# A change to a kernel

A Trainium2 kernel in raw Bass. Each change is traced through the code before it is run; then its result is given, and at the end why.

## The inputs

From the reference program:

~~~python
D_MODEL = 2048
BATCH = 1
SEQ = 128
DEPTH = 1
DEC_BATCH = 1
DEC_SEQ = 256
PAST_LEN = 128
GRID_W = 64
N_HEADS = 16
N_KV_HEADS = 4
HEAD_DIM = D_MODEL // N_HEADS
Q_WIDTH = N_HEADS * HEAD_DIM
KV_WIDTH = N_KV_HEADS * HEAD_DIM
HY_WIDTH = D_MODEL // 2
HY_SHORT_K = 3
HY_EMB_DIM = 33
HY_FILTER_HIDDEN = 64
HY_FAST_DECAY = 0.3
HY_SLOW_DECAY = 1.5
HY_DECAY_TARGET = 1e-2
N_BRANCH = 2
IN_WIDTH = Q_WIDTH + 2 * KV_WIDTH + 3 * HY_WIDTH + N_BRANCH * D_MODEL
N_EXPERTS = 16
EXPERT_FF = D_MODEL // 2
CAPACITY_FACTOR = 2
Q_BLOCK = 128
ROPE_THETA = 10000.0
NORM_EPS = 1e-6
kernel_name = 'hybrid_diffusion_attn_hyena_ec_step'
~~~

The reference program's inputs, by name, type and shape:

~~~text
x_prompt: float32 [1, 128, 2048]
x_sample: float32 [1, 256, 2048]
cache_k_ctx: float32 [1, 1, 128, 4, 128]
cache_v_ctx: float32 [1, 1, 128, 4, 128]
c: float32 [1, 2048]
c_ctx: float32 [2048]
w_ada: float32 [1, 2048, 12288]
b_ada: float32 [1, 12288]
g_pre_mix: float32 [1, 2048]
g_post_mix: float32 [1, 2048]
g_pre_ffn: float32 [1, 2048]
g_post_ffn: float32 [1, 2048]
w_in: float32 [1, 2048, 10240]
q_norm_g: float32 [1, 128]
k_norm_g: float32 [1, 128]
w_attn_o: float32 [1, 2048, 2048]
hy_conv_w: float32 [1, 3, 3072]
hy_conv_b: float32 [1, 3072]
hy_f1_w: float32 [1, 33, 64]
hy_f1_b: float32 [1, 64]
hy_sin_freq: float32 [1, 64]
hy_f2_w: float32 [1, 64, 64]
hy_f2_b: float32 [1, 64]
hy_f3_w: float32 [1, 64, 2048]
hy_skip: float32 [1, 1024]
w_hy_o: float32 [1, 1024, 2048]
w_out: float32 [1, 2048, 2048]
w_router: float32 [1, 2048, 16]
w_exp_gate: float32 [1, 16, 2048, 1024]
w_exp_up: float32 [1, 16, 2048, 1024]
w_exp_down: float32 [1, 16, 1024, 2048]
~~~

## The kernel

This version passes the check below. Parts that the changes do not touch are left out, as marked.

~~~python
from contextlib import ExitStack
import math
import numpy as np
import concourse.bass as bass
from concourse import mybir
F32 = mybir.dt.float32
ALU = mybir.AluOpType
ACT = mybir.ActivationFunctionType
AX_X = mybir.AxisListType.X
ds = bass.ds
P = 128
D = 2048
KT = D // P
NC_ = 512
HK = 8
TC, TL = 128, 256
T = TC + TL
TH = T // 2
MT = T // P
SEG = ((0, TC), (TC, T))
NH, NKV, HD = 16, 4, 128
GRP = NH // NKV
KVW = NKV * HD
# ... lines 24 to 29 stand in the diff
CAPC, CAPL = 2 * TC // NE, 2 * TL // NE
# ... lines 31 to 46 left out
C_COND, C_BADA, C_GPRE1, C_GPOST1, C_GPRE2, C_GPOST2, C_CW, C_CB, C_SKIP = 0, 32, 128, 144, 160, 176, 192, 264, 288
N_COLS = 296
# ... lines 49 to 52 left out
def build(nc, x_prompt, x_sample, cache_k, cache_v, cols, w_ada, w_in, qk_g, w_attn_o, f1_w, f_vec, f2_w,
# ... lines 54 to 56 left out
    with ctx:
        def sb(name, n):
            return ctx.enter_context(nc.sbuf_tensor(name, [P, n], F32))
        def sem(name):
            return ctx.enter_context(nc.semaphore(name))
        def view(t, off, *dims):
            n = int(np.prod(dims))
            v = t[:, off:off + n]
            if len(dims) == 1:
                return v
            names = "abcd"[:len(dims)]
            return v.rearrange(f"p ({' '.join(names)}) -> p {' '.join(names)}",
                               **{k: d for k, d in zip(names[1:], dims[1:])})
        ring_t = sb("ring", 4 * HK * NC_)
        RA, RB, RC = sb("RA", MT * D), sb("RB", MT * D), sb("RC", MT * D)
        RE, RF, RG = sb("RE", 2 * MT * D), sb("RF", 3072), sb("RG", 2048)
        KC = sb("KC", N_COLS + N_TABS)
        MODS = sb("MODS", 192 + 64 + 64)
        SM = sb("SM", 184)
        XX = sb("XX", 3840)
        ring = view(ring_t, 0, 4, HK, NC_)
        wide = view(ring_t, 0, 4, KT, 2 * P)
# ... lines 79 to 82 left out
        col = KC[:, 0:N_COLS]
# ... lines 84 to 95 left out
        hT = view(RB, 0, KT, T)
# ... lines 97 to 104 left out
        mixT = view(RC, 0, KT, T)
# ... lines 106 to 112 left out
        fv = view(RE, 11776, 3)
# ... lines 114 to 120 stand in the diff
        qN = [view(t, off, 4, MT, HD) for t, off in q_at]
# ... lines 122 to 132 left out
        t_a, t_b = view(RF, 1536, NC_), view(RF, 2048, NC_)
# ... lines 134 to 139 stand in the diff
        early_w, late_w = [view(RC, 4096 + j * 512, HYH, P) for j in range(4)], \
# ... lines 141 to 153 left out
        acc_c = [view(RG, 0, NC_), view(RG, NC_, NC_)]
        acc_b = [view(RG, 3 * NC_, NC_), view(RF, 2048, NC_)]
# ... lines 156 to 177 left out
        smx = view(SM, 20, MT)
# ... lines 179 to 185 stand in the diff
        MODS_AT = 384
        def bank(b, n=512, off=0, p0=0, p1=P):
            return PS[p0:p1, b, off:off + n]
        landed = [sem(f"landed{j}") for j in range(4)]
        blocks_used = sem("blocks_used")
        hy_tile, qkv_tile, wo_tile = (sem(n) for n in ("hy_tile", "qkv_tile", "wo_tile"))
        unit, unit_read, unit_added, unit_weights, mixed = (
            sem(n) for n in ("unit", "unit_read", "unit_added", "unit_weights", "mixed"))
        piece_in = [sem(f"piece_in{j}") for j in range(12)]
        piece_used, gu_done, down_done = sem("piece_used"), sem("gu_done"), sem("down_done")
# ... lines 196 to 203 stand in the diff
        sumsq1, xn1, xn1_a = (sem(n) for n in ("sumsq1", "xn1", "xn1_a"))
        means, roots = sem("means"), sem("roots")
        tr1, tr1_v, tr1_a, f_rev0 = sem("tr1"), sem("tr1_v"), sem("tr1_a"), sem("f_rev0")
        f_mm, f_arg, f_sin, f_taps, f_tapmm = (sem(n) for n in ("f_mm", "f_arg", "f_sin", "f_taps", "f_tapmm"))
        f_sumdiff, f_dft, f_spec_a, f_spec_v = (sem(n) for n in ("f_sumdiff", "f_dft", "f_spec_a", "f_spec_v"))
        mod1_read, conv_free, conv_mid = sem("mod1_read"), sem("conv_free"), sem("conv_mid")
        u_ready, u_tr, u_cp, u_dft, z_ready, z_inv, yh_done = (
            sem(n) for n in ("u_ready", "u_tr", "u_cp", "u_dft", "z_ready", "z_inv", "yh_done"))
        qkv_raw, qk_done = sem("qkv_raw"), sem("qk_done")
# ... lines 213 to 218 left out
        sig_ready, forms = sem("sig_ready"), sem("forms")
        one_ready, ada_used, acc_ready = sem("one_ready"), sem("ada_used"), sem("acc_ready")
# ... lines 221 to 230 left out
        facc_zero, xe_st, sc_st, e_silu, e_h, e_htr, e_hT, e_yc, e_sc, e_acc = (
            sem(n) for n in ("facc_zero", "xe_st", "sc_st", "e_silu", "e_h", "e_htr", "e_hT", "e_yc", "e_sc",
                             "e_acc"))
# ... lines 234 to 260 stand in the diff
            if p_:
# ... lines 262 to 268 left out
        def unit_at(which, p, j):
            return HEAD_UNITS.index((which, p, j)) + 1
        def sum_at(which, p, c):
            return HEAD_SUMS.index((which, p, c)) + 1
        def by_unit(n):
            return N_GH <= n < N_GA and not from_ada(n)
        def last_unit(n):
# ... lines 276 to 286 stand in the diff
        def home_of(e, q):
# ... lines 288 to 302 left out
        def block(w, h, c):
            return w[h * HK * P:(h + 1) * HK * P, ds(c * NC_, NC_)].rearrange("(k p) n -> p k n", p=P)
        def columns_of(w, c, s):
            return w[:, c * NC_ + s * 2 * P:c * NC_ + (s + 1) * 2 * P].rearrange("(k p) n -> p k n", p=P)
        blk = ctx.enter_context(nc.Block())
        @blk.sync
        def _(sp):
# ... lines 310 to 334 left out
            sp.dma_start(first_b, rows_of_first(6, 8)).then_inc(first_in, 16)
            turn(2, [(w_ada, 0, 2), (w_ada, 1, 2), (w_ada, 0, 6), (w_ada, 1, 6)])
# ... lines 337 to 369 stand in the diff
                else:
                    sp.wait_ge(blocks_used, by_pe(n - 4))
            def half_block(n, w, h, c):
                slot_free(n)
                sp.dma_start(ring[:, n % 4], block(w, h, c)).then_inc(landed[n % 4], 16)
# ... lines 375 to 386 stand in the diff
                half_block(N_GH + 5 * c + 3, w_hy_o, 0, c)
# ... lines 388 to 484 left out
        def _(pe):
            mm, trp = nc.tensor.matmul, nc.tensor.transpose
# ... lines 487 to 507 left out
            def ada_sums(b, acc=acc_c, to=None):
                pe.wait_ge(acc_ready, b - 7)
                for j in range(4):
# ... lines 511 to 532 stand in the diff
                        w = first_a[:, k, :]
# ... lines 534 to 541 left out
            def tokens(n, b0, lhs, free, free_at, done, then):
# ... lines 543 to 655 left out
            for c in range(4):
                last = first_channels(c, HK + 4, KT)
# ... lines 658 to 671 stand in the diff
                last.then_inc(u_tr, 1)
# ... lines 673 to 705 left out
                last.then_inc(at_trq, 1)
# ... lines 707 to 721 stand in the diff
                elif p == 5:
# ... lines 723 to 726 left out
                    u_tokens(1, 1, 5)
# ... lines 728 to 733 stand in the diff
                elif p == 9:
# ... lines 735 to 737 left out
                    inverse(0)
                elif p < 13:
                    inverse(p - 9)
                elif p < 16:
                    pe.wait_ge(z_ready, p - 10)
                    u_spectrum(1, p - 13)
                elif p == 16:
                    pe.wait_ge(z_ready, 6)
# ... lines 746 to 751 stand in the diff
                    pe.wait_ge(yh_done, 8)
# ... lines 753 to 756 left out
                    keys(2, 5)
# ... lines 758 to 771 stand in the diff
                pe.wait_ge(at_qT, h + 1)
# ... lines 773 to 785 left out
            def attend(h):
# ... lines 787 to 792 left out
                for kt in range(3):
# ... lines 794 to 806 stand in the diff
                elif p > 0:
                    pe.wait_ge(unit_read, unit_at(which, p - 1, 6 - j))
            def weights_of(p):
                return early_w if p < 3 else late_w
            def gate_units(p, j0, j1):
                n, w = gate_at(p), weights_of(p)
                for j in range(j0, j1):
                    bank_read("gate", p, j)
                    b = H0[j % 2]
                    if j == 0:
                        block_in(n)
                        last = product(b, quarter(n, 0, 0), lambda k: hT[:, k, 0:TH], True)
# ... lines 819 to 837 stand in the diff
# ... lines 838 to 840 left out
                for j in range(j0, j1):
                    bank_read("proj", p, j)
                    b = H1[j % 2]
                    if j == 0:
                        block_in(n)
                        last = product(b, part(0, 0), lambda k: hyT[:, k, 0:TH], True, HYH)
# ... lines 847 to 853 stand in the diff
                    elif j == 4:
                        last = product(b, part(0, 1), lambda k: hyT[:, k, TH:T], False, HYH)
# ... lines 856 to 862 stand in the diff
# ... lines 863 to 915 left out
            def proj_pair(p):
# ... lines 917 to 923 left out
                product(b0, quarter(n, 0, 0), lambda k: head(k)[:, 0:TH], True).then_inc(p_unit, 1)
# ... lines 925 to 931 stand in the diff
                pe.wait_ge(p_added, 3 * p + 1)
                product(b1, lambda k: p_w1[:, k, :], lambda k: o_s1[:, k, :], True).then_inc(p_unit, 1)
# ... lines 934 to 1219 left out
        def _(act):
# ... lines 1221 to 1271 left out
            def middle_tap(i):
                for j in range(4):
                    if j < 3:
                        act.wait_ge(hy_tile, i * 3 + (j + 1))
                    else:
                        act.wait_ge(blocks_used, i * 2 + (4 * B_HY + 2))
# ... lines 1278 to 1287 stand in the diff
                A(uN[:, m, half * NC_:(half + 1) * NC_], bank(b), ACT.Copy).then_inc(u_cp, 1)
# ... lines 1289 to 1344 left out
                act.nop().then_inc(at_exp, 1)
# ... lines 1346 to 1368 stand in the diff
                A(mixT[:, 2 * p + 1, :], mixT[:, 2 * p + 1, :], ACT.Tanh, scale=0.5).then_inc(sig_ready, 1)
# ... lines 1370 to 1535 left out
        def _(pool):
# ... lines 1537 to 1553 left out
            def head_roots(i):
# ... lines 1555 to 1571 stand in the diff
                add_units("gate", p, 11)
# ... lines 1573 to 1631 left out
        def _(dve):
# ... lines 1633 to 1705 left out
            def ada_half(h, tiles, acc, k0=0, k1=HK):
                for k in range(k0, k1):
                    kk, w = h * HK + k, tiles(k)
                    for c in range(2):
                        if kk == 0:
                            last = ts_(acc[c], w, cond[:, kk, c:c + 1], None, ALU.mult)
                        else:
                            last = stt(out=acc[c], in0=w, scalar=cond[:, kk, c:c + 1], in1=acc[c],
                                       op0=ALU.mult, op1=ALU.add)
                    if k == HK - 1:
                        last.then_inc(ada_used, 1)
                    dve.drain()
# ... lines 1718 to 1721 left out
            filter_spectrum(11)
# ... lines 1723 to 1730 stand in the diff
                    w = col[:, ds(i * 4 + (C_CW + 48 * tap + j), 1)]
                    for lo, hi in SEG:
                        a, b = (lo + 1, hi) if tap == 0 else (lo, hi - 1)
                        o = -1 if tap == 0 else 1
                        last = stt(out=hyT[:, ds(i * 4 + j, 1), a:b].rearrange("p o t -> p (o t)"),
                                   in0=bank(j, b - a, a + o), scalar=w,
                                   in1=hyT[:, ds(i * 4 + j, 1), a:b].rearrange("p o t -> p (o t)"),
                                   op0=ALU.mult, op1=ALU.add)
                    if tap == 0:
                        dve.drain()
                last.then_inc(conv_free, 1)
            def outer_taps(i):
                for j in range(4):
                    outer_tap(i, j)
            def gated_input(half):
                a, b = HYT + 4 * half, 2 * HYT + 4 * half
                dve.drain()
                tt(hyT[:, b:b + 4, :], hyT[:, b:b + 4, :], hyT[:, a:a + 4, :], ALU.mult).then_inc(u_ready, 1)
            def ada_fold(acc):
# ... lines 1750 to 1790 stand in the diff
# ... lines 1791 to 1805 left out
            def hyena_out(n):
                dve.wait_ge(z_inv, n + 1)
                dve.drain()
                stt(out=tmp[:, 0:T], in0=hyT[:, 2 * HYT + n, :], scalar=col[:, C_SKIP + n:C_SKIP + n + 1],
                    in1=bank(5, T), op0=ALU.mult, op1=ALU.add)
                dve.drain()
                tt(hyT[:, n, :], tmp[:, 0:T], hyT[:, n, :], ALU.mult).then_inc(yh_done, 1)
# ... lines 1813 to 1856 left out
            def qk_norm(i, raw):
                qk_squares(i, raw)
# ... lines 1859 to 1893 stand in the diff
                V.reduce_max(mx[:, p, 0:1], bank(B_S[0], 384), AX_X)
# ... lines 1895 to 1918 left out
            def ada_beside_heads(k0, k1):
                for k in range(k0, k1):
# ... lines 1921 to 1927 left out
                    if k % 16 == 15:
                        ada_fold(acc_c)
# ... lines 1930 to 1936 stand in the diff
                if p > 0:
                    dve.wait_ge(unit, unit_at("proj", p - 1, 3))
                b = wide[:, n % 4]
                for h in range(2):
                    ks = slice(h * HYH, (h + 1) * HYH)
                    tt(w[h], b[:, ks, P:2 * P], b[:, ks, 0:P], ALU.subtract)
                dve.drain()
                for h in range(2):
                    ks = slice(HK + h * HYH, HK + (h + 1) * HYH)
                    last = tt(w[2 + h], b[:, ks, P:2 * P], w[h], ALU.subtract)
                last.then_inc(unit_weights, 1)
# ... lines 1948 to 1979 left out
            def head_forms(form):
# ... lines 1981 to 1991 left out
                if form == 4:
# ... lines 1993 to 1999 stand in the diff
                tt(b[:, 0:HK, P:2 * P], b[:, HK:KT, P:2 * P], b[:, 0:HK, P:2 * P], ALU.subtract)
                tt(w2, b[:, HK:KT, P:2 * P], w1, ALU.subtract).then_inc(unit_weights, 1)
# ... lines 2002 to 2017 left out
            def merge_attn(p, j):
# ... lines 2019 to 2026 left out
                tt(mixT[:, 2 * p + j, :], mixT[:, 2 * p + j, :], sig_a[j], ALU.add).then_inc(mixed, 1)
            def ada_steps(p, k0, k1):
# ... lines 2029 to 2045 stand in the diff
# ... lines 2046 to 2366 left out
        lo, hi = math.log(1e-2) / 1.5, math.log(1e-2) / 0.3
# ... lines 2368 to 2423 left out
~~~

## The check

Each version is built for the chip and then run in the instruction-level simulator with its race detector on. The run must end, and the outputs must be finite and agree with the reference within bounds. A version can fail by a data race, a semaphore race, a deadlock, NaN or inf, wrong values, a read of memory that it has not written, or a refusal by the build. The simulator fills memory that was never written with NaN and refuses most reads of bytes that still belong to an earlier tile.

## Change 1, to the kernel above

~~~diff
--- before.py
+++ after.py
@@ -24,6 +24,7 @@
 HYW = D // 2
 HYT = HYW // P
 HYH = HYT // 2
+PAIRS = range(2, 12)
 PAST = 128
 NE = 16
 FF = D // 2
@@ -114,7 +115,6 @@
         hyT = view(RE, 0, 3 * HYT, T)
         first_a, first_b = view(RC, 0, 6, NC_), view(RF, 0, 2, NC_)
         first_c = view(RE, 9216, 4, NC_)
-        ada8 = [view(RE, 5120, HK, NC_), view(RE, 1536, 6, NC_), view(RF, 1024, 2, NC_)]
         uN = view(RE, 9216, MT, HYW)
         kN, vN = view(RE, 3072, MT, KVW), view(RE, 4608, MT, KVW)
         q_at = ((RF, 0), (RE, 6144), (RE, 7680), (RE, 9216))
@@ -134,6 +134,10 @@
         gain_b = view(RF, 2560, 2, HD)
         sig_a, y_a = [view(RA, 5760, T), view(RE, 11776, T)], [view(XX, 3072, T), view(XX, 3456, T)]
         h_s1, h_s2, h_s4 = view(XX, 0, HK, TH), view(XX, 1536, HK, TH), view(RA, 4224, HK, TH)
+        f_s3, f_s4 = view(RC, 0, HK, TH), view(RC, 1536, HK, TH)
+        f_w1, f_w2 = view(RF, 0, HK, P), view(RF, 1024, HK, P)
+        y_f = [view(XX, 3072, 2, T), view(RE, 11264, 2, T)]
+        spare_f = [view(RE, 9216 + j * TH, TH) for j in range(3)]
         u_s1, u_s2, u_s4 = view(XX, 3072, HYH, TH), view(RE, 3072, HYH, TH), view(RE, 3840, HYH, TH)
         y_h = [view(RG, 1024, T), view(RE, 11776, T)]
         spare = [view(RE, 10752, TH), view(RE, 10944, TH), view(RA, 5760, TH)]
@@ -179,7 +183,7 @@
         m8 = view(SM, 12, 8)
         rstd_r, ss_r = view(SM, 48, MT), view(SM, 51, MT)
         PS = ctx.enter_context(nc.psum_tensor("PS", [P, 8, 512], F32))
-        H0, H1, B_Q0, B_Q, B_S, B_P, B_O = (3, 5), (4, 2), 5, 6, (0, 1), (0, 1), 6
+        HY_B, H0, H1, B_Q0, B_Q, B_S, B_P, B_O = ((4, 5), (2, 3)), (3, 5), (4, 2), 5, 6, (0, 1), (0, 1), 6
         B_T, B_TR1 = (0, 1, 6, 7), (4, 5, 7)
         B_DOWN = ((2, 3), (0, 1), (2, 3), (0, 1))
         A0, A1 = (3, 5), (4, 0)
@@ -196,8 +200,7 @@
         small_in, x_in, filt_in, f3_in, dec_in, dft_in, inv_in, qk_in, cache_in, xres_in, wr_in = (
             sem(n) for n in ("small_in", "x_in", "filt_in", "f3_in", "dec_in", "dft_in", "inv_in", "qk_in",
                              "cache_in", "xres_in", "wr_in"))
-        first_in, third_in, ada8_in, ada8_hi, hT_ready = (
-            sem(n) for n in ("first_in", "third_in", "ada8_in", "ada8_hi", "hT_ready"))
+        first_in, third_in, hT_ready = (sem(n) for n in ("first_in", "third_in", "hT_ready"))
         xs_in = [sem("xs_in0"), sem("xs_in1")]
         out_done = sem("out_done")
         cond_ready, rows_copied, cols_done = sem("cond_ready"), sem("rows_copied"), sem("cols_done")
@@ -234,27 +237,33 @@
         y_half = sem("y_half")
         sumsq4, diag2_ready, g2_bc, g2_used, y_ready = (
             sem(n) for n in ("sumsq4", "diag2_ready", "g2_bc", "g2_used", "y_ready"))
-        IN_GA = 5 * KT // 2
+        IN_HEADS = 3 * len(PAIRS)
+        IN_GA = IN_HEADS + 5 * KT // 2
         MEAN_QK, MEAN_OUT, MEAN_ROUTER, MEAN_Y = 1, 6, 9, 10
         B_HY = ADA_A // 2
         N_QKV = 4 * (B_HY + 6)
-        N_GH = N_QKV + 16
+        N_GH = N_QKV + 24
         N_GA = N_GH + 20
         N_WO = N_GA + 24
         N_EX = N_WO + 8
         def from_ada(n):
-            if n < 4 * B_HY or n >= N_WO:
-                return False
+            if N_QKV <= n < N_GH:
+                return n % 4 >= 2
             if N_GH <= n < N_GA:
                 return (n - N_GH) % 5 in (1, 4)
             if N_GA <= n < N_WO:
                 return (n - N_GA) % 3 == 2
-            return n % 4 >= 2 and not N_QKV <= n < N_QKV + 8
+            return False
+        def no_load(n):
+            return N_QKV + 16 <= n < N_GH and n % 4 >= 2
+        def arrived(n):
+            return 16 * (n // 4) + (0, 16, -16, -16)[n % 4] - (32 if n % 4 >= 2 and n >= N_GH else 0)
         def gate_at(p):
             return N_GH + 5 * (p // 2) + p % 2 * 2
         def hyo_at(p):
             return N_GH + 5 * (p // 2) + 3
-        HEAD_UNITS, HEAD_SUMS = [], []
+        HEAD_UNITS = [("hyena", s_, j) for s_ in PAIRS for j in range(7)]
+        HEAD_SUMS = [("hyena", s_, c_) for s_ in PAIRS for c_ in (11, 22, 12)]
         for p_ in range(KT // 2):
             HEAD_UNITS += [("gate", p_, j) for j in range(4 if p_ else 5)]
             HEAD_SUMS += [("gate", p_, 11)]
@@ -276,11 +285,11 @@
             c, r = (n - N_GH) // 5, (n - N_GH) % 5
             return unit_at("proj", 2 * c + 1, 6) if r == 3 else unit_at("gate", 2 * c + r // 2, 6)
         def by_pe(n):
-            return sum(not from_ada(i) and not by_unit(i) for i in range(n + 1))
+            return 4 * B_HY + 2 + sum(not from_ada(i) and not by_unit(i) for i in range(N_QKV, n + 1))
         def by_dve(n):
-            return sum(from_ada(i) for i in range(n + 1))
+            return 8 + sum(from_ada(i) and not no_load(i) for i in range(N_QKV, n + 1))
         def qkv_at(i):
-            return N_QKV + 2 * i + 2 * max(0, i - 4)
+            return N_QKV + 4 * i
         QKV_ORDER = (4, 5, 0, 1, 2, 3)
         RING, SUMS, ROWS, SELS, OUTS = [0, 1, 2, 3, 4, 5, 6, 7], [8, 9, 10], [11, 12, 13], [14, 15], [16]
         HOMES = RING + SUMS + ROWS + SELS + OUTS + RING + SUMS + ROWS + SELS + RING + ROWS + RING + ROWS + RING + ROWS[:1] + RING
@@ -337,33 +346,46 @@
             sp.wait_ge(f_tapmm, 4 * MT)
             sp.dma_start(first_c, rows_of_first(8, 12)).then_inc(third_in, 16)
             turn(3, [(w_ada, 0, 3), (w_ada, 1, 3), (w_ada, 0, 7), (w_ada, 1, 7)])
-            def rows_of_ada8(k0, k1):
-                return w_ada[k0 * P:k1 * P, 8 * NC_:9 * NC_].rearrange("(k p) n -> p k n", p=P)
-            sp.wait_ge(f_dft, 12)
-            sp.dma_start(ada8[0], rows_of_ada8(0, 8)).then_inc(ada8_in, 16)
             sp.wait_ge(blocks_used, 4 * B_HY - 2)
             sp.dma_start(ring[:, 1, 0:4, :], rows_of_first(12, 16)).then_inc(landed[1], 16)
-            sp.dma_start(ada8[1], rows_of_ada8(8, 14)).then_inc(ada8_hi, 16)
-            sp.dma_start(ada8[2], rows_of_ada8(14, 16)).then_inc(ada8_hi, 16)
-            sp.wait_ge(blocks_used, 4 * B_HY - 3)
-            sp.dma_start(ring[:, 0], block(w_in, 0, 7)).then_inc(landed[0], 16)
-            for h in range(2):
-                sp.wait_ge(blocks_used, 4 * B_HY - 1 + h)
-                sp.dma_start(ring[:, 2 + h], block(w_ada, h, 9)).then_inc(landed[2 + h], 16)
-            sp.wait_ge(blocks_used, 2 + 4 * B_HY)
-            sp.dma_start(ring[:, 1], block(w_in, 1, 7)).then_inc(landed[1], 16)
-            def hyena_turn(i):
-                sp.wait_ge(blocks_used, i * 2 + (4 * B_HY - 1))
-                sp.dma_start(ring[:, 0], block(w_in, 0, i + 6)).then_inc(landed[0], 16)
-                for h in range(2):
-                    sp.wait_ge(ada_used, i * 2 + (h - 1))
-                    sp.dma_start(ring[:, 2 + h], block(w_ada, h, i + 8)).then_inc(landed[2 + h], 16)
-                sp.wait_ge(blocks_used, i * 2 + 4 * B_HY)
-                sp.dma_start(ring[:, 1], block(w_in, 1, i + 6)).then_inc(landed[1], 16)
-            with sp.Fori(2, 6) as i:
-                hyena_turn(i)
+            def hyena_pair(s):
+                if s == 2:
+                    sp.wait_ge(blocks_used, 4 * B_HY - 3)
+                elif s == 3:
+                    sp.wait_ge(blocks_used, 4 * B_HY + 2)
+                else:
+                    sp.wait_ge(unit, unit_at("hyena", s - 2, 6))
+                sp.dma_start(wide[:, s % 2], columns_of(w_in, 6 + s // 2, s % 2)).then_inc(landed[s % 2], 16)
+            def hyena_ada(b, h):
+                if b == 8:
+                    sp.wait_ge(blocks_used, 4 * B_HY - 1 + h)
+                else:
+                    sp.wait_ge(ada_used, 2 * (b - 9) + h + 1)
+                sp.dma_start(ring[:, 2 + h], block(w_ada, h, b)).then_inc(landed[2 + h], 16)
+            hyena_pair(2)
+            hyena_ada(8, 0)
+            hyena_ada(8, 1)
+            hyena_pair(3)
+            hyena_ada(9, 0)
+            hyena_pair(4)
+            hyena_ada(9, 1)
+            hyena_pair(5)
+            hyena_pair(6)
+            hyena_ada(10, 0)
+            hyena_pair(7)
+            hyena_ada(10, 1)
+            hyena_pair(8)
+            hyena_pair(9)
+            hyena_ada(11, 0)
+            hyena_pair(10)
+            hyena_ada(11, 1)
+            hyena_pair(11)
             def slot_free(n):
-                if from_ada(n - 4):
+                if N_QKV <= n < N_QKV + 2:
+                    sp.wait_ge(unit, unit_at("hyena", 10 + n - N_QKV, 6))
+                elif n < N_QKV + 4:
+                    sp.wait_ge(ada_used, 7 + n - (N_QKV + 2))
+                elif from_ada(n - 4):
                     sp.wait_ge(ada_used, by_dve(n - 4))
                 elif by_unit(n - 4):
                     sp.wait_ge(unit, last_unit(n - 4))
@@ -375,12 +397,30 @@
             def two_tiles(n, w, c, s):
                 slot_free(n)
                 sp.dma_start(wide[:, n % 4], columns_of(w, c, s)).then_inc(landed[n % 4], 16)
-            for i in range(6):
-                for h in range(2):
-                    half_block(qkv_at(i) + h, w_in, h, QKV_ORDER[i])
-                if i >= 4:
-                    for h in range(2):
-                        half_block(qkv_at(i) + 2 + h, w_ada, h, 10 + i)
+            def of_qkv(i, h):
+                half_block(qkv_at(i) + h, w_in, h, QKV_ORDER[i])
+            def of_ada(b, h):
+                half_block(qkv_at(b - 12) + 2 + h, w_ada, h, b)
+            of_qkv(0, 0)
+            of_ada(12, 0)
+            of_qkv(0, 1)
+            of_ada(12, 1)
+            of_qkv(1, 0)
+            of_ada(13, 0)
+            of_qkv(1, 1)
+            of_ada(13, 1)
+            of_qkv(2, 0)
+            of_qkv(2, 1)
+            of_ada(14, 0)
+            of_qkv(3, 0)
+            of_ada(14, 1)
+            of_qkv(3, 1)
+            of_qkv(4, 0)
+            of_ada(15, 0)
+            of_qkv(4, 1)
+            of_ada(15, 1)
+            of_qkv(5, 0)
+            of_qkv(5, 1)
             for c in range(4):
                 two_tiles(N_GH + 5 * c, w_in, 16 + c, 0)
                 half_block(N_GH + 5 * c + 1, w_ada, 0, 16 + c)
@@ -511,22 +551,7 @@
                     last = mm(bank(7, 2, to + 2 * j) if to else PS[:, 6, ds(b * 8 + 2 * j, 2)], acc[0][:, paired(j)], halves, start=True, stop=True)
                 last.then_inc(cols_done, 1)
             def block_in(n):
-                pe.wait_ge(landed[n % 4], 16 * (n // 4) + (16 if n % 4 == 1 else 0))
-            def channels(i, sums=None):
-                for h in range(2):
-                    pe.wait_ge(landed[h], (i + B_HY) * 16 + 16 * h)
-                    for c in range(4):
-                        if h == 0:
-                            pe.wait_ge(conv_free, i * 4 + (c + 1))
-                        for k in range(HK):
-                            last = mm(bank(c, T), ring[:, h, k, c * P:(c + 1) * P],
-                                      hT[:, h * HK + k, :], start=(h == 0 and k == 0),
-                                      stop=(h == 1 and k == HK - 1))
-                        if h == 1 and c < 3:
-                            last.then_inc(hy_tile, 1)
-                        if sums is not None and h == 0 and c == 1:
-                            ada_sums(sums)
-                    last.then_inc(blocks_used, 1)
+                pe.wait_ge(landed[n % 4], arrived(n))
             def first_channels(c, k0, k1):
                 for k in range(k0, k1):
                     if k < 6:
@@ -658,14 +683,51 @@
                 if c < 3:
                     last.then_inc(hy_tile, 1)
             last.then_inc(blocks_used, 2)
+            def quarter(n, h, c):
+                return lambda k: wide[:, n % 4, h * HK + k, c * P:(c + 1) * P]
+            def product(b, w, x, start, kn=HK):
+                for k in range(kn):
+                    last = mm(bank(b, TH), w(k), x(k), start=start and k == 0, stop=k == kn - 1,
+                              skip_group_check=not start)
+                return last
+            def hyena_units(s):
+                n = s % 2
+                for j in range(7):
+                    if j >= 2:
+                        pe.wait_ge(unit_read, unit_at("hyena", s, j - 2))
+                    elif s >= 4:
+                        pe.wait_ge(unit_read, unit_at("hyena", s - 2, 6 - j))
+                    elif s == 3:
+                        pe.wait_ge(conv_free, 4)
+                    b = HY_B[s % 2][j % 2]
+                    if j == 0:
+                        pe.wait_ge(landed[n], 16 * (B_HY + s // 2 + n))
+                        last = product(b, quarter(n, 0, 0), lambda k: hT[:, k, 0:TH], True)
+                    elif j == 1:
+                        last = product(b, quarter(n, 1, 0), lambda k: hT[:, HK + k, 0:TH], True)
+                    elif j == 2:
+                        pe.wait_ge(forms, 1)
+                        pe.wait_ge(unit_weights, 3 * (s - 2) + 1)
+                        last = product(b, lambda k: f_w2[:, k, :], lambda k: h_s2[:, k, :], False)
+                    elif j == 3:
+                        last = product(b, lambda k: f_w1[:, k, :], lambda k: h_s1[:, k, :], True)
+                    elif j == 4:
+                        pe.wait_ge(unit_weights, 3 * (s - 2) + 2)
+                        last = product(b, quarter(n, 0, 1), lambda k: f_s3[:, k, :], False)
+                    elif j == 5:
+                        last = product(b, quarter(n, 1, 1), lambda k: f_s4[:, k, :], False)
+                    else:
+                        pe.wait_ge(unit_weights, 3 * (s - 2) + 3)
+                        last = product(b, quarter(n, 1, 0), lambda k: hT[:, HK + k, TH:T], False)
+                    last.then_inc(unit, 1)
             pe.wait_ge(one_ready, 2)
-            channels(1)
-            ada_sums(8, acc_b)
-            channels(2, sums=9)
+            for s in PAIRS:
+                hyena_units(s)
+                if s == 5:
+                    ada_sums(8)
+                elif s == 8:
+                    ada_sums(9, acc_b)
             ada_sums(10)
-            with pe.Fori(3, 6) as i:
-                channels(i)
-                ada_sums(i + 8)
             def u_tokens(half, m, b):
                 for c in range(4):
                     last = trp(bank(b, P, c * P), hyT[:, 2 * HYT + half * 4 + c, m * P:(m + 1) * P], ident)
@@ -707,15 +769,17 @@
             def beside_qkv(p):
                 if p == 0:
                     pe.wait_ge(u_ready, 1)
+                    pe.wait_ge(unit_read, unit_at("hyena", 10, 6))
                     u_tokens(0, 0, 4)
                 elif p == 1:
                     u_tokens(0, 1, 5)
                 elif p == 2:
-                    pe.wait_ge(conv_free, 28)
+                    pe.wait_ge(unit_read, unit_at("hyena", 11, 6))
                     u_tokens(0, 2, 3)
                 elif p == 3:
                     pe.wait_ge(u_cp, 3)
                     u_spectrum(0, 0)
+                    ada_sums(11, acc_b)
                 elif p == 4:
                     pe.wait_ge(u_ready, 2)
                     u_tokens(1, 0, 5)
@@ -728,6 +792,7 @@
                 elif p == 7:
                     pe.wait_ge(z_ready, 2)
                     u_spectrum(0, 2)
+                    ada_sums(12)
                 elif p == 8:
                     pe.wait_ge(u_cp, 5)
                     u_tokens(1, 2, 5)
@@ -746,6 +811,8 @@
                     inverse(4)
                 elif p < 20:
                     inverse(p - 12)
+                    if p == 17:
+                        ada_sums(13)
                 elif p == 24:
                     pe.wait_ge(qk_done, 1)
                     pe.wait_ge(cache_in, 32)
@@ -758,14 +825,14 @@
                 elif p == 28:
                     pe.wait_ge(at_kT, 2)
                     keys(3, 3)
-                elif p == 32:
+                elif p == 26 + 1:
                     ada_sums(14)
                 elif p == 34:
                     pe.wait_ge(at_kT, 4)
                     queries(0)
             for i in range(6):
-                tokens(qkv_at(i), 0, hT, conv_free if i == 0 else qkv_raw,
-                       (lambda m: 25 + m) if i == 0 else (lambda m: 3 * (i - 1) + m + 1),
+                tokens(qkv_at(i), 0, hT, unit_read if i == 0 else qkv_raw,
+                       (lambda m: unit_at("hyena", 11 if m == 2 else 10, 6)) if i == 0 else (lambda m: 3 * (i - 1) + m + 1),
                        qkv_tile, lambda h, m: beside_qkv(6 * i + 3 * h + m))
             def scores(h):
                 g = h // GRP
@@ -794,13 +861,6 @@
                     last = mm(bank(B_O, TL, TC), vcN[:, g] if kt == 2 else vN[:, 1 + kt, g],
                               probT[:, kt * 256:(kt + 1) * 256], start=kt == 0, stop=kt == 2)
                 last.then_inc(at_o, 1)
-            def quarter(n, h, c):
-                return lambda k: wide[:, n % 4, h * HK + k, c * P:(c + 1) * P]
-            def product(b, w, x, start, kn=HK):
-                for k in range(kn):
-                    last = mm(bank(b, TH), w(k), x(k), start=start and k == 0, stop=k == kn - 1,
-                              skip_group_check=not start)
-                return last
             def bank_read(which, p, j):
                 if j >= 2:
                     pe.wait_ge(unit_read, unit_at(which, p, j - 2))
@@ -819,19 +879,19 @@
                     elif j == 1:
                         last = product(b, quarter(n, 1, 0), lambda k: hT[:, HK + k, 0:TH], True)
                     elif j == 2:
-                        pe.wait_ge(forms, 1)
-                        pe.wait_ge(unit_weights, 5 * p + 1)
+                        pe.wait_ge(forms, 2)
+                        pe.wait_ge(unit_weights, IN_HEADS + 5 * p + 1)
                         last = product(b, lambda k: w[2 + k // HYH][:, k % HYH, :], lambda k: h_s2[:, k, :], False)
                     elif j == 3:
                         last = product(b, lambda k: w[k // HYH][:, k % HYH, :], lambda k: h_s1[:, k, :], True)
                     elif j == 4:
-                        pe.wait_ge(forms, 2)
-                        pe.wait_ge(unit_weights, 5 * p + 2)
+                        pe.wait_ge(forms, 3)
+                        pe.wait_ge(unit_weights, IN_HEADS + 5 * p + 2)
                         last = product(b, quarter(n, 0, 1), lambda k: hT[:, k, TH:T], False)
                     elif j == 5:
                         last = product(b, quarter(n, 1, 1), lambda k: h_s4[:, k, :], False)
                     else:
-                        pe.wait_ge(unit_weights, 5 * p + 3)
+                        pe.wait_ge(unit_weights, IN_HEADS + 5 * p + 3)
                         last = product(b, quarter(n, 1, 0), lambda k: hT[:, HK + k, TH:T], False)
                     last.then_inc(unit, 1)
             def proj_units(p, j0, j1):
@@ -847,7 +907,7 @@
                     elif j == 1:
                         last = product(b, part(1, 0), lambda k: hyT[:, HYH + k, 0:TH], True, HYH)
                     elif j == 2:
-                        pe.wait_ge(unit_weights, 5 * p + 4)
+                        pe.wait_ge(unit_weights, IN_HEADS + 5 * p + 4)
                         last = product(b, lambda k: w[1][:, k, :], lambda k: u_s2[:, k, :], False, HYH)
                     elif j == 3:
                         last = product(b, lambda k: w[0][:, k, :], lambda k: u_s1[:, k, :], True, HYH)
@@ -856,7 +916,7 @@
                     elif j == 5:
                         last = product(b, part(1, 1), lambda k: u_s4[:, k, :], False, HYH)
                     else:
-                        pe.wait_ge(unit_weights, 5 * p + 5)
+                        pe.wait_ge(unit_weights, IN_HEADS + 5 * p + 5)
                         last = product(b, part(1, 0), lambda k: hyT[:, HYH + k, TH:T], False, HYH)
                     last.then_inc(unit, 1)
             pe.wait_ge(qkv_raw, 18)
@@ -925,7 +985,7 @@
                 if p > 0:
                     pe.wait_ge(p_added, 3 * p)
                 product(b1, quarter(n, 1, 0), lambda k: head(HK + k)[:, 0:TH], True).then_inc(p_unit, 1)
-                pe.wait_ge(forms, 3)
+                pe.wait_ge(forms, 4)
                 pe.wait_ge(unit_weights, IN_GA + 4 * p + 3)
                 pe.wait_ge(p_copied, 4 * p + 1)
                 product(b0, lambda k: p_w2[:, k, :], lambda k: o_s2[:, k, :], False).then_inc(p_unit, 1)
@@ -1278,10 +1338,39 @@
                     A(hyT[:, ds(i * 4 + j, 1), :], bank(j, T), ACT.Identity,
                       bias=col[:, ds(i * 4 + (C_CB + j), 1)],
                       scale=col[:, ds(i * 4 + (C_CW + 24 + j), 1)]).then_inc(conv_mid, 1)
+            def read_units(which, p, j0, j1):
+                if which == "hyena":
+                    dst, x, b = [y_f[p % 2][:, 0, :], y_f[p % 2][:, 1, :]], spare_f, HY_B[p % 2]
+                elif which == "gate":
+                    dst, x, b = [mixT[:, 2 * p, :], mixT[:, 2 * p + 1, :]], spare, H0
+                else:
+                    dst, x, b = y_h, spare, H1
+                to = (dst[0][:, 0:TH], x[0], dst[1][:, 0:TH], dst[1][:, TH:T], x[1], x[2], dst[0][:, TH:T])
+                for j in range(j0, j1):
+                    act.wait_ge(unit, unit_at(which, p, j))
+                    if which == "hyena" and j == 0 and p >= 4:
+                        act.wait_ge(conv_free, 2 * p - 2)
+                    if which == "proj" and j == 0 and p > 0:
+                        act.wait_ge(mixed, 2 * p)
+                    if j in (1, 4, 5):
+                        code = {1: 11, 4: 22, 5: 12}[j]
+                        before = [i + 1 for i in range(sum_at(which, p, code) - 1) if HEAD_SUMS[i][2] == code]
+                        if before:
+                            act.wait_ge(unit_added, before[-1])
+                    if which == "gate" and j == 6:
+                        A(to[j], bank(b[j % 2], TH), ACT.Tanh, scale=0.5).then_inc(unit_read, 1)
+                    else:
+                        A(to[j], bank(b[j % 2], TH), ACT.Copy).then_inc(unit_read, 1)
+            def middle_taps(s):
+                for i in range(2):
+                    tile = 2 * s + i
+                    act.wait_ge(unit_added, sum_at("hyena", s, 12 if i else 11))
+                    A(hyT[:, tile, :], y_f[s % 2][:, i, :], ACT.Identity, bias=col[:, C_CB + tile:C_CB + tile + 1],
+                      scale=col[:, C_CW + 24 + tile:C_CW + 25 + tile]).then_inc(conv_mid, 1)
             middle_tap(0)
-            act.wait_ge(acc_ready, 1)
-            with act.Fori(1, 6) as i:
-                middle_tap(i)
+            for s in PAIRS:
+                read_units("hyena", s, 0, 7)
+                middle_taps(s)
             def u_copy(n, b):
                 half, m = n // MT, n % MT
                 act.wait_ge(u_tr, n + 1)
@@ -1346,23 +1435,6 @@
             def head_out(h):
                 act.wait_ge(at_o, h + 1)
                 A(qN[h // 4][:, h % 4, :, :].rearrange("p m d -> p (m d)"), bank(B_O, T), ACT.Copy).then_inc(at_oc, 1)
-            def read_units(which, p, j0, j1):
-                dst = [mixT[:, 2 * p, :], mixT[:, 2 * p + 1, :]] if which == "gate" else y_h
-                b = H0 if which == "gate" else H1
-                to = (dst[0][:, 0:TH], spare[0], dst[1][:, 0:TH], dst[1][:, TH:T], spare[1], spare[2], dst[0][:, TH:T])
-                for j in range(j0, j1):
-                    act.wait_ge(unit, unit_at(which, p, j))
-                    if which == "proj" and j == 0 and p > 0:
-                        act.wait_ge(mixed, 2 * p)
-                    if j in (1, 4, 5):
-                        last = sum_at(which, p, {1: 11, 4: 22, 5: 12}[j]) - 1
-                        before = [i + 1 for i in range(last) if HEAD_SUMS[i][2] == {1: 11, 4: 22, 5: 12}[j]]
-                        if before:
-                            act.wait_ge(unit_added, before[-1])
-                    if which == "gate" and j == 6:
-                        A(to[j], bank(b[j % 2], TH), ACT.Tanh, scale=0.5).then_inc(unit_read, 1)
-                    else:
-                        A(to[j], bank(b[j % 2], TH), ACT.Copy).then_inc(unit_read, 1)
             def half_tanh(p):
                 act.wait_ge(unit_added, sum_at("gate", p, 12))
                 A(mixT[:, 2 * p, 0:TH], mixT[:, 2 * p, 0:TH], ACT.Tanh, scale=0.5)
@@ -1555,17 +1627,26 @@
                 pool.wait_ge(means, i + (MEAN_QK + 1))
                 g_.tensor_tensor(rstd, ss, neghalf, ALU.pow).then_inc(roots, 1)
             def add_units(which, p, c):
-                dst = [mixT[:, 2 * p, :], mixT[:, 2 * p + 1, :]] if which == "gate" else y_h
+                if which == "hyena":
+                    dst, x = [y_f[p % 2][:, 0, :], y_f[p % 2][:, 1, :]], spare_f
+                elif which == "gate":
+                    dst, x = [mixT[:, 2 * p, :], mixT[:, 2 * p + 1, :]], spare
+                else:
+                    dst, x = y_h, spare
                 if c == 11:
                     pool.wait_ge(unit_read, unit_at(which, p, 1))
-                    d, x = dst[0][:, 0:TH], spare[0]
+                    d, x = dst[0][:, 0:TH], x[0]
                 elif c == 22:
                     pool.wait_ge(unit_read, unit_at(which, p, 4))
-                    d, x = dst[1][:, TH:T], spare[1]
+                    d, x = dst[1][:, TH:T], x[1]
                 else:
                     pool.wait_ge(unit_read, unit_at(which, p, 5))
-                    d, x = dst[1][:, 0:TH], spare[2]
+                    d, x = dst[1][:, 0:TH], x[2]
                 g_.tensor_tensor(d, d, x, ALU.add).then_inc(unit_added, 1)
+            for s in PAIRS:
+                add_units("hyena", s, 11)
+                add_units("hyena", s, 22)
+                add_units("hyena", s, 12)
             for i in range(4):
                 head_roots(i)
             for p in range(KT // 2):
@@ -1723,8 +1804,6 @@
             modulate_a(2)
             modulate_a(3)
             dve.drain()
-            dve.wait_ge(f_spec_a, 6)
-            V.memset(SM[:, 121:122], 0.0).then_inc(conv_free, 4)
             def outer_tap(i, j):
                 dve.wait_ge(conv_mid, i * 4 + (j + 1))
                 for tap in range(2):
@@ -1750,41 +1829,75 @@
                 tt(acc[0][0:64, :], acc[0][0:64, :], acc[0][64:128, :], ALU.add)
                 dve.drain()
                 tt(acc[0][64:128, :], acc[1][0:64, :], acc[1][64:128, :], ALU.add).then_inc(acc_ready, 1)
-            def ada_rows(b, slot, load):
-                if b is not None:
-                    dve.wait_ge(cols_done, b)
-                for h in range(2):
-                    dve.wait_ge(landed[slot + h], load)
-                    ada_half(h, lambda k: ring[:, slot + h, k, :], acc_c)
-                ada_fold(acc_c)
-            def ada_load(b, n):
-                ada_rows(b, n % 4, 16 * (n // 4))
+            def outer_taps_of(s):
+                for i in range(2):
+                    tile = 2 * s + i
+                    dve.wait_ge(conv_mid, tile + 1)
+                    for tap in range(2):
+                        w = col[:, C_CW + 48 * tap + tile:C_CW + 48 * tap + tile + 1]
+                        for lo, hi in SEG:
+                            a, b = (lo + 1, hi) if tap == 0 else (lo, hi - 1)
+                            o = -1 if tap == 0 else 1
+                            last = stt(out=hyT[:, tile, a:b], in0=y_f[s % 2][:, i, a + o:b + o], scalar=w,
+                                       in1=hyT[:, tile, a:b], op0=ALU.mult, op1=ALU.add)
+                        if tap == 0:
+                            dve.drain()
+                    last.then_inc(conv_free, 1)
+            def ada_steps_of(b, k0, k1, acc=acc_c, before=None):
+                for k in range(k0, k1):
+                    h = k // HK
+                    if k == 0:
+                        dve.wait_ge(cols_done, b if before is None else before)
+                    if k % HK == 0:
+                        n = qkv_at(b - 12) + 2 + h
+                        dve.wait_ge(landed[2 + h], arrived(n) if b >= 12 else 16 * (B_HY + b - 7))
+                    ada_half(h, lambda i: ring[:, 2 + h, i, :], acc, k % HK, k % HK + 1)
+                    if k == KT - 1:
+                        ada_fold(acc)
+            def hyena_steps(k0, k1):
+                for k in range(k0, k1):
+                    b = 8 + k // KT
+                    ada_steps_of(b, k % KT, k % KT + 1, acc_b if b % 2 else acc_c, max(8, b - 1))
+            def hyena_forms():
+                tt(h_s1, hT[:, 0:HK, TH:T], hT[:, HK:KT, TH:T], ALU.add)
+                dve.drain()
+                tt(h_s2, h_s1, hT[:, 0:HK, 0:TH], ALU.subtract)
+                dve.wait_ge(blocks_used, 4 * B_HY - 3)
+                tt(f_s3, hT[:, 0:HK, 0:TH], hT[:, 0:HK, TH:T], ALU.subtract)
+                dve.drain()
+                tt(f_s4, hT[:, HK:KT, 0:TH], h_s2, ALU.subtract).then_inc(forms, 1)
+            def hyena_weights(s):
+                b = wide[:, s % 2]
+                dve.wait_ge(landed[s % 2], 16 * (B_HY + s // 2 + s % 2))
+                if s > 2:
+                    dve.wait_ge(unit, unit_at("hyena", s - 1, 3))
+                tt(f_w1, b[:, 0:HK, P:2 * P], b[:, 0:HK, 0:P], ALU.subtract)
+                dve.drain()
+                tt(f_w2, b[:, HK:KT, P:2 * P], f_w1, ALU.subtract).then_inc(unit_weights, 1)
+                tt(b[:, 0:HK, P:2 * P], b[:, HK:KT, P:2 * P], b[:, 0:HK, P:2 * P], ALU.subtract)\
+                    .then_inc(unit_weights, 1)
+                dve.drain()
+            def fourth_hyena(s):
+                b = wide[:, s % 2]
+                dve.wait_ge(unit, unit_at("hyena", s, 1))
+                tt(b[:, HK:KT, 0:P], b[:, HK:KT, 0:P], f_w2, ALU.subtract).then_inc(unit_weights, 1)
+                dve.drain()
             dve.wait_ge(cond_ready, 3)
-            dve.wait_ge(ada8_in, 16)
-            ada_half(0, lambda k: ada8[0][:, k, :], acc_b, 0, 4)
-            outer_taps(0)
-            ada_half(0, lambda k: ada8[0][:, k, :], acc_b, 4, HK)
-            dve.wait_ge(ada8_hi, 32)
-            ada_half(1, lambda k: ada8[1][:, k, :] if k < 6 else ada8[2][:, k - 6, :], acc_b)
-            ada_fold(acc_b)
-            for h in range(2):
-                dve.wait_ge(landed[2 + h], 16 * B_HY + 16)
-                ada_half(h, lambda k: ring[:, 2 + h, k, :], acc_c, 0, 4)
-                if h == 0:
-                    outer_tap(1, 0)
+            hyena_forms()
+            hyena_weights(2)
+            for s in PAIRS:
+                if s == 2:
+                    outer_taps(0)
                 else:
-                    outer_tap(1, 2)
-                ada_half(h, lambda k: ring[:, 2 + h, k, :], acc_c, 4, HK)
-                if h == 0:
-                    outer_tap(1, 1)
-            ada_fold(acc_c)
-            outer_tap(1, 3)
-            with dve.Fori(2, 5) as i:
-                ada_rows(i + 8, 2, i * 16 + 16 * B_HY)
-                outer_taps(i)
-            gated_input(0)
-            ada_load(13, N_QKV - 2)
-            outer_taps(5)
+                    outer_taps_of(s - 1)
+                fourth_hyena(s)
+                hyena_steps(6 * (s - 2), 6 * (s - 2) + 3)
+                if s == 10:
+                    gated_input(0)
+                if s < 11:
+                    hyena_weights(s + 1)
+                hyena_steps(6 * (s - 2) + 3, 6 * (s - 2) + 6)
+            outer_taps_of(11)
             gated_input(1)
             def product(half, j):
                 hs = slice(half * NC_, (half + 1) * NC_)
@@ -1859,35 +1972,51 @@
                 for m in range(MT):
                     qk_rotate(i, m)
                 qk_ready()
+            hyena_steps(60, 64)
+            ada_steps_of(12, 0, 12)
             product(0, 0)
+            ada_steps_of(12, 12, KT)
             product(0, 1)
             dve.wait_ge(qk_in, 32)
+            dve.wait_ge(cols_done, 12)
             gained_rope(1)
             qk_norm(0, 0)
             product(0, 2)
             gained_rope(0)
-            for n in range(4):
-                hyena_out(n)
-            for j in range(3):
-                product(1, j)
-            for n in range(4, 8):
-                hyena_out(n)
+            ada_steps_of(13, 0, 6)
+            hyena_out(0)
+            ada_steps_of(13, 6, 10)
+            hyena_out(1)
+            ada_steps_of(13, 10, 14)
+            hyena_out(2)
+            ada_steps_of(13, 14, KT)
+            hyena_out(3)
+            product(1, 0)
+            ada_steps_of(14, 0, 3)
+            product(1, 1)
+            ada_steps_of(14, 3, 6)
+            product(1, 2)
+            ada_steps_of(14, 6, 9)
+            hyena_out(4)
+            ada_steps_of(14, 9, 13)
+            hyena_out(5)
+            ada_steps_of(14, 13, KT)
+            hyena_out(6)
+            hyena_out(7)
             qk_norm(1, 6)
+            ada_steps_of(15, 0, HK)
             qk_norm(2, 9)
-            ada_load(14, qkv_at(4) + 2)
-            qk_norm(3, 12)
-            tt(h_s1, hT[:, 0:HK, TH:T], hT[:, HK:KT, TH:T], ALU.add)
             tt(u_s1, hyT[:, 0:HYH, TH:T], hyT[:, HYH:HYT, TH:T], ALU.add)
             dve.drain()
-            tt(h_s2, h_s1, hT[:, 0:HK, 0:TH], ALU.subtract)
             tt(hyT[:, 0:HYH, TH:T], hyT[:, 0:HYH, 0:TH], hyT[:, 0:HYH, TH:T], ALU.subtract)
-            dve.drain()
             tt(h_s4, hT[:, HK:KT, 0:TH], h_s2, ALU.subtract)
             dve.wait_ge(at_kT, 4)
             dve.wait_ge(out_done, 32)
             tt(u_s2, u_s1, hyT[:, 0:HYH, 0:TH], ALU.subtract)
             dve.drain()
             tt(u_s4, hyT[:, HYH:HYT, 0:TH], u_s2, ALU.subtract).then_inc(forms, 1)
+            ada_steps_of(15, HK, KT)
+            qk_norm(3, 12)
             def maxima(h):
                 p = h % 2
                 dve.wait_ge(at_s, h + 1)
@@ -1930,7 +2059,7 @@
             STEPS = (2, 4, 4, 6) + (4,) * 12
             STEP_AT = [sum(STEPS[:t]) for t in range(KT + 1)]
             def in_ring(n):
-                dve.wait_ge(landed[n % 4], 16 * (n // 4) + (16 if n % 4 == 1 else 0))
+                dve.wait_ge(landed[n % 4], arrived(n))
             def pair_weights(p):
                 n, w = gate_at(p), early_w if p < 3 else late_w
                 in_ring(n)
@@ -1993,7 +2122,7 @@
                     last.then_inc(forms, 1)
                 dve.drain()
             def three_weights(n, w1, w2):
-                dve.wait_ge(landed[n % 4], 16 * (n // 4) + (16 if n % 4 == 1 else 0))
+                dve.wait_ge(landed[n % 4], arrived(n))
                 b = wide[:, n % 4]
                 tt(w1, b[:, 0:HK, P:2 * P], b[:, 0:HK, 0:P], ALU.subtract)
                 dve.drain()
@@ -2029,17 +2158,11 @@
                 n = N_GA + 3 * p + 2
                 if k0 == 0:
                     dve.wait_ge(cols_done, 20 + p // 2)
-                    dve.wait_ge(landed[n % 4], 16 * (n // 4) + (16 if n % 4 == 1 else 0))
+                    dve.wait_ge(landed[n % 4], arrived(n))
                 ada_half(p % 2, lambda k: ring[:, n % 4, k, :], acc_c, k0, k1)
                 if k1 == HK and p % 2:
                     ada_fold(acc_c)
-            dve.wait_ge(cols_done, 15)
-            for h in range(2):
-                in_ring(qkv_at(5) + 2 + h)
-                ada_half(h, lambda k: ring[:, 2 + h, k, :], acc_c)
-                if h == 0:
-                    pair_weights(0)
-            ada_fold(acc_c)
+            pair_weights(0)
             for t in range(KT):
                 p = t // 2
                 if t % 2 == 0 and t > 0:
~~~

### Trace

1. Hunks in order.
- `PAIRS = range(2, 12)` is new, and `ada8` goes.
- New views: `f_s3`, `f_s4` (RC 0 to 3072), `f_w1`, `f_w2` (RF 0 to 2048), `y_f` (XX 3072, RE 11264), `spare_f` (RE 9216).
- `HY_B` takes banks (4,5) and (2,3). The `ada8` semaphores go.
- Ring numbering changes: `N_GH = N_QKV + 24`, `from_ada`, `no_load`, `arrived`, `by_pe`, `by_dve`, `IN_HEADS`.
- SP gets a written-out order for the hyena pairs, the ada blocks and qkv.
- PE: `channels` becomes `hyena_units`. The `beside_qkv` waits change, `ada_sums` calls move, and the `forms` and `unit_weights` counts shift.
- ACT: `read_units` moves up and `middle_taps` is new. Pool: `add_units("hyena")`.
- DVE: the `f_spec_a` wait and the memset that raised `conv_free` by 4 go. New are `outer_taps_of`, `ada_steps_of`, `hyena_forms`, `hyena_weights` and a fresh interleaving.

2. Do the landed counts fit, with B standing for `B_HY`? Slot 0 stands at B loads before pair 2, and s=2 waits 16*(B+1). For s=3 the extra load of `rows_of_first(12, 16)` makes it 16*(B+2), which is `B_HY + 1 + 1`. The last trips give B+5 for s=10 and B+6 for s=11. `N_QKV = 4*(B+6)`, so `arrived` gives B+6 for slot 0 and B+7 for slot 1, each one more than before. Slot 2 has blocks 8 to 11 at B+1 to B+4, and block 12 gives (B+6)-1 = B+5. Block 15 is B+8. At `N_GH` the quotient is B+12, and subtracting 3 leaves B+9. All agree.

3. Slot release. `ada_used` gets 1, 2 from block 8. `hyena_ada(9,0)` waits 1 and `hyena_ada(11,1)` waits 6. `slot_free(N_QKV+2)` waits 7 and the next waits 8. `by_dve(N_QKV+2)` is 9, and at `N_GH - 2` it is 16, which is eight blocks of two. `by_pe(N_QKV)` is 4B+3, because `channels` no longer raises `blocks_used`. These counts close.

4. Weights. `hyena_weights(s)` raises `unit_weights` to 3(s-2)+1 and +2, and `fourth_hyena(s)` raises it to +3. PE waits exactly these at j=2, 4 and 6. Can `f_w2` be overwritten while read? `hyena_weights(s+1)` waits unit (s,3), and units complete in order. `fourth_hyena` modifies columns that unit 1 read, and it waits unit 1. Ten pairs give 30, which is `IN_HEADS`, so the gate counts start right.

5. Accumulators: block 10 reuses `acc_c` after `cols_done` 9 (block 8 summed). Block 11 reuses `acc_b` after 10. Block 12 waits 12, which PE reaches at `beside_qkv(3)`. That needs `acc_ready` 4, folded at `hyena_steps(60, 64)` just before. PE at p=3 also needs `u_cp` 3, which ACT supplies from PE's first three transposes. DVE's `gated_input(0)` at s=10 has given `u_ready` 1. No cycle shows. The same wait orders the later use of `t_b` (RF 2048) after `acc_b` is read.

6. PSUM. Pairs alternate banks (4,5) and (2,3). Bank reuse waits `unit_read` j-2 within a pair, and 6-j of pair s-2 between pairs. For s=3 it waits `conv_free` 4, which is now the four outer taps of group 0. The qkv tokens take banks 0, 1, 2, and m=2 waits (11,6), the last read of bank 2. Bank 3 was last read at (11,5), so `u_tokens(0, 2, 3)` behind (11,6) is safe as a bank matter. Who last read banks 4 and 5 before s=2 lies in lines left out.

7. `y_f` reuse between pairs: `act.wait_ge(conv_free, 2 * p - 2)`. For p=4 that is 6, which is 4 plus two from `outer_taps_of(2)`. For p=11 it is 20, which is 4 plus two for each of s=2 to 9. The buffer of the earlier same-parity pair has been read. This closes for the loop, but not for what follows it.

8. What follows on those bytes? `uN = view(RE, 9216, MT, HYW)` with HYW 1024, so row m=2 begins at RE 11264. `y_f[1]` is `view(RE, 11264, 2, T)`, RE 11264 to 12032. `u_copy(2)` has half 0 and m=2 and writes RE 11264 to 11776. Is DVE finished with `y_f[1]` then? Its last reader is `outer_taps_of(11)`, which comes after `hyena_steps(54, 60)`.
- ACT: `u_copy(2)` waits only `u_tr` 3. ACT program order puts it after `middle_taps(11)`, whose waits cover the Pool sums, but DVE's taps start only from the `conv_mid` that ACT raises there.
- PE: `u_tr` 3 comes from p=2, whose wait was `conv_free, 28` and is now `unit_read, unit_at("hyena", 11, 6)`. p=0 waits `u_ready` 1, issued at s=10, before `outer_taps_of(11)`. PE waits for `u_ready` 2 only at p=4.
- SP: `of_qkv(0, 0)` needs unit (10,6), and behind it in order `ada_used` 6, which is block 10 at step 48, at s=9.
None of these printed waits depends on DVE's last outer taps. The removed wait on 28 formerly implied that the outer taps were done.

9. Does the overlap matter to the other side cells? `spare_f` at RE 9216 is read by Pool, and `middle_taps(11)` waits `unit_added` for 12, after 22 and 11, so `u_copy(0)` there is safe. `y_f[0]` in XX is not part of `uN`. Only `y_f[1]` meets `uN` row 2.

10. Could an unseen ACT wait close step 8? The ACT lines between `middle_taps(11)` and `u_copy(2)` are left out. The printed `kN` region (hyT tiles 8 to 11) would call for `u_ready` 1 only, so no visible need forces a wait on the last taps.

11. `hyena_forms` reads all of `hT` early on DVE, behind `cond_ready` 3 and DVE's own modulation, while the `f_spec_a` wait is gone. Whether ACT writes part of `hT` is in lines left out, so this stays a secondary possibility of the same class.

12. Weighing: counts, ring slots and accumulators agree, and no deadlock shows. The unordered pair is ACT's write of `uN` row 2 against DVE's read of `y_f[1]` for s=11, at RE 11264 to 11776. The Trainium skill's architecture page says engines run independently and synchronise only through semaphores, and none in the printed lines joins these two. The forecast is a data race, with some doubt from the omitted ACT lines.

Verdict before the run: it fails with a data race (chance of passing: 24 in 100).

### Result

The version failed with a data race.

~~~text
RaceCondition: Single-core race (core 0)
READ(XX) without proper synchronization with prior op WRITE(XX) which is Activation instruction #47, but this READ is only synchronized with Activation instructions through #45.
Prior Instruction I-7234 : ACT Activation wait:S[unit]>=7 out=[dt.float32@XX_set+3264:[[3840, 128], [1, 192]]] in=[dt.float32@PS_set+2048:[[4096, 128], [1, 192]], 0, 1, 0] func=ActivationFunctionType.Copy  update:S[unit_read]++1
Current Instruction I-7236 : ACT Activation wait:S[unit_added]>=1 out=[dt.float32@RE_set+1536:[[12288, 128], [1, 384]]] in=[dt.float32@XX_set+3072:[[3840, 128], [1, 384]], dt.float32@KC_set+268:[[474, 128], [1, 1]], dt.float32@KC_set+220:[[474, 128], [1, 1]], 0] func=ActivationFunctionType.Identity  update:S[conv_mid]++1
~~~

## Trying a fix

Pair 2's `read_units` copy at j=6 waits `unit` 7 and writes XX 3264, the upper half of `y_f[0][:, 0, :]`. The prior op, Activation #47, is that copy. `middle_taps(2)` reads all 384 columns from XX 3072 after only `unit_added` 1, which follows Pool's wait for unit j=1 and orders nothing about j=6. ACT's program order is no completion wait. The new `middle_taps` lines lack a wait for `unit_read` at j=6; one before the tile loop covers every pair. Two further orderings fail on the printed lines: for step 8's `uN` overwrite they show no order, which a wait for `conv_free` 24 (4 + 2*10) would give, and `ada_steps_of(14, 0, 3)` wants `cols_done` 14 before `product(1, 1)`, while PE reaches `ada_sums(13)` at p=17 only past p=15's `z_ready` 5. Calling it at p=14 breaks that cycle.

~~~diff
--- before.py
+++ after.py
@@ -776,4 +776,5 @@
                 elif p == 2:
                     pe.wait_ge(unit_read, unit_at("hyena", 11, 6))
+                    pe.wait_ge(conv_free, 24)
                     u_tokens(0, 2, 3)
                 elif p == 3:
@@ -807,4 +808,6 @@
                     pe.wait_ge(z_ready, p - 10)
                     u_spectrum(1, p - 13)
+                    if p == 14:
+                        ada_sums(13)
                 elif p == 16:
                     pe.wait_ge(z_ready, 6)
@@ -812,6 +815,4 @@
                 elif p < 20:
                     inverse(p - 12)
-                    if p == 17:
-                        ada_sums(13)
                 elif p == 24:
                     pe.wait_ge(qk_done, 1)
@@ -1363,4 +1364,5 @@
                         A(to[j], bank(b[j % 2], TH), ACT.Copy).then_inc(unit_read, 1)
             def middle_taps(s):
+                act.wait_ge(unit_read, unit_at("hyena", s, 6))
                 for i in range(2):
                     tile = 2 * s + i
~~~

The self-wait is reachable, since all seven copies precede it and raise `unit_read`. DVE reaches `conv_free` 24 without needing PE's p=2. Block 13 folds before `hyena_out(3)`, needing only inverses up to p=11, so `ada_sums(13)` at p=14 can run, followed by block 14. The main risk is a hidden race: early writes to XX, RF and RC, with the `f_spec_a` wait gone, meet users in left-out lines. Passing is somewhat more likely than not. Chance of passing: 60 in 100.

The patched version deadlocked.

~~~text
DeadlockException: Deadlock detected!
simulate(): machine quiescent with 52 timeline(s) still parked — deadlock:
  core 0 I-110: parked on SemWait { wait: SyncWait { sync_type: semaphore, id: 202, ant_name: Some("ada_used"), wait_mode: sem_ge_imm, wait_value: Some(2), wait_reg: None }, receive_overhead_ns: 0 }
  core 0 I-1294: parked on DeviceAcquire { device: Engine { engine: PE, component: WAIT_STAGE }, role: OTHER, parts: DeviceParts { mask: 65535, mode: 0 } }
  core 0 I-1294: parked on SemWait { wait: SyncWait { sync_type: semaphore, id: 101, ant_name: Some("landed1"), wait_mode: sem_ge_imm, wait_value: Some(112), wait_reg: None }, receive_overhead_ns: 29 }
  core 0 I-1295: parked on DeviceAcquire { device: Engine { engine: PE, component: WAIT_STAGE }, role: OTHER, parts: DeviceParts { mask: 65535, mode: 0 } }
[cut]
~~~

### A second try, on top of the first

The first race no longer shows; a deadlock that it hid does. The printed, cut message leaves PE on `landed1` at 112 and instruction I-110 on `ada_used` 2. With `B_HY` likely 4, 112 is pair 5's 16*(4 + 2 + 1). The `ada_used` 2 wait fits `hyena_ada(9, 1)`, which SP issues before `hyena_pair(5)`. DVE raises `ada_used` to 2 at step 15, in s=4's second `hyena_steps`; `hyena_weights(5)` stands before that and waits for pair 5. So SP waits for DVE and DVE for SP's later load. The repair here issues pair 5 first. The later turns hold: counts 3, 5 and 6 come at steps 23, 39 and 47, after weights for pairs 6, 9 and 10, already issued; count 4 comes at step 31, before weights for pair 8.

~~~diff
--- before.py
+++ after.py
@@ -369,6 +369,6 @@
             hyena_ada(9, 0)
             hyena_pair(4)
+            hyena_pair(5)
             hyena_ada(9, 1)
-            hyena_pair(5)
             hyena_pair(6)
             hyena_ada(10, 0)
~~~

`hyena_pair(5)` waits `unit` (3, 6), which needs nothing from block 9, so DVE passes `hyena_weights(5)` and raises `ada_used` 2; `hyena_ada(9, 1)` lands before step 24. Slots 1 and 3 are separate, so no landed count shifts. The remaining qkv and ada turns also close in a recount. What stays open is a race in the buffers whose other users are left out, such as XX, RF and RC. Chance of passing: 66 in 100.

The patched version passed the check.

The run confirms the order the check needed, though not on a chip; no hunk was tested alone. The ACT wait and both reorderings cure their faults. "Two further orderings fail" rests on the printed lines in both cases: no run reported either. For `uN` those lines show nothing else that puts ACT's write of row 2 behind DVE's last taps. The wait for `conv_free` 24 supplies that order, and only an order in left-out ACT lines could make it unneeded. The 4 for `B_HY` was a guess.

## Why change 1 failed

An engine's read of bytes it has just written must be ordered after the write, by a wait that covers the write or by a drain, as DVE does here with `dve.drain()`; the Trainium skill's VectorE page reports stale same-engine reads without one. Before, `middle_tap` read a PSUM bank behind PE's semaphores, so no ACT result was read back. Harm on a chip stays unclear: the page measures other forms.

For the second fault: a load that an engine waits for must not stand, on the in-order queue that issues it, behind a wait for that engine's later work.

The trace in hindsight. The outcome was reached by a wrong cause. Step 8 decided it, with `uN` row 2 against `y_f[1]`. Step 12 is false in "The unordered pair is ACT's write of `uN` row 2 against DVE's read": the reported pair lies inside ACT, already at s=2. No step tested `middle_taps` against the copy just before it; step 7 looked at reuse between pairs. The printed lines show no order for step 8's pair, and no run reported it. The patched version waits there, so whether left-out ACT lines already gave an order stays open. Step 12's "no deadlock shows" is false: step 3 checked the `ada_used` values of the SP order, but not whether DVE reaches them before it needs the next pair. The second run stopped there. Step 5's "No cycle shows" held for block 12, but nobody carried the recount on to block 14, where `ada_sums(13)` stood too late; no run reached that cycle, and the first try moved the call on the printed lines alone. Steps 6, 10 and 11 leaned on left-out lines. Step 11's doubt about `hT` drew no report in the patched version.

To carry over. When a raw Bass change makes one engine read a buffer it has just filled in pieces, check that a wait or a drain covers the last piece, not only the piece another engine summed. When loads and steps are interleaved anew, walk each queue in order and check that every awaited count is raised before its raiser needs a later load.
